# A change to a kernel

A Trainium2 kernel in Tile for eight cores. Each change is traced through the code before it is run; then its result is given, and at the end why.

## The inputs

From the reference program:

~~~python
D_MODEL = 1024
BATCH = 1
SEQ = 512
DEPTH = 1
D_MIX = D_MODEL
MLSTM_WIDTH = D_MIX // 2
MLSTM_HEADS = 4
MLSTM_HEAD_DIM = MLSTM_WIDTH // MLSTM_HEADS
MLSTM_CHUNK = 64
CONV_WIDTH = 4
POOL_WIDTH = D_MIX - MLSTM_WIDTH
POOL_WINDOWS = (2, 4, 8, 16)
POOL_GROUPS = len(POOL_WINDOWS)
POOL_GROUP_DIM = POOL_WIDTH // POOL_GROUPS
N_IN = 4 * MLSTM_WIDTH + 2 * MLSTM_HEADS + POOL_WIDTH
N_EXPERTS = 32
TOP_K = 4
D_FF = D_MODEL
SWIGLU_LIMIT = 7.0
SWIGLU_ALPHA = 1.702
EXPERT_BLOCK = 128
EPS = 1e-5
kernel_name = "hybrid_mlstm_pool_moe_block"
_drawn_inputs = setup_float32
def setup_float32(seed: int = 0) -> dict:
    key = jax.random.key(0)
    ks = jax.random.split(key, 20)
    f32 = jnp.float32
    L_, D, E, F, H = DEPTH, D_MODEL, N_EXPERTS, D_FF, MLSTM_HEADS
    nrm = lambda k, shape, s: jax.random.normal(k, shape, f32) * s
    x = jax.random.normal(ks[0], (BATCH, SEQ, D), f32)
    norm1_g = 1.0 + nrm(ks[1], (L_, D), 0.02)
    w_in = nrm(ks[2], (L_, D, N_IN), D ** -0.5)
    ig_b = nrm(ks[3], (L_, H), 0.1)
    fg_b = jnp.broadcast_to(jnp.linspace(3.0, 6.0, H, dtype=f32), (L_, H)) + nrm(ks[4], (L_, H), 0.1)
    conv_w = nrm(ks[5], (L_, CONV_WIDTH, 2 * MLSTM_WIDTH), CONV_WIDTH ** -0.5)
    head_norm_g = 1.0 + nrm(ks[6], (L_, MLSTM_WIDTH), 0.02)
    pool_w = nrm(ks[7], (L_, POOL_GROUPS, POOL_GROUP_DIM, POOL_GROUP_DIM), POOL_GROUP_DIM ** -0.5)
    pool_scale = 1.0 + nrm(ks[8], (L_, POOL_WIDTH), 0.02)
    w_out = nrm(ks[9], (L_, D_MIX, D), D_MIX ** -0.5)
    norm2_g = 1.0 + nrm(ks[10], (L_, D), 0.02)
    w_router = nrm(ks[11], (L_, D, E), D ** -0.5)
    b_router = nrm(ks[12], (L_, E), 0.01)
    w_gate = nrm(ks[13], (L_, E, D, F), D ** -0.5)
    b_gate = nrm(ks[14], (L_, E, F), 0.01)
    w_up = nrm(ks[15], (L_, E, D, F), D ** -0.5)
    b_up = nrm(ks[16], (L_, E, F), 0.01)
    w_down = nrm(ks[17], (L_, E, F, D), F ** -0.5)
    b_down = nrm(ks[18], (L_, E, D), 0.01)
    normf_g = 1.0 + nrm(ks[19], (D,), 0.02)
    return {"x": x, "norm1_g": norm1_g, "w_in": w_in, "ig_b": ig_b, "fg_b": fg_b,
            "conv_w": conv_w, "head_norm_g": head_norm_g, "pool_w": pool_w,
            "pool_scale": pool_scale, "w_out": w_out, "norm2_g": norm2_g,
            "w_router": w_router, "b_router": b_router, "w_gate": w_gate,
            "b_gate": b_gate, "w_up": w_up, "b_up": b_up, "w_down": w_down,
            "b_down": b_down, "normf_g": normf_g}
def setup_float32(seed=0):
    import zlib
    import numpy as np
    out = dict(_drawn_inputs(seed))
    spreads = {}
    factors = {'ig_b': 64.0,
     'head_norm_g': 2.67,
     'b_router': 2.748,
     'b_gate': 25.351,
     'b_up': 26.509,
     'b_down': 24.212,
     'normf_g': 22.781,
     'pool_scale': 2.836}
    for name, (base, spread) in spreads.items():
        noise = np.random.default_rng([zlib.crc32(name.encode()), seed]).standard_normal(out[name].shape)
        drawn = base * np.exp(spread * noise) if base else spread * noise
        out[name] = __import__('jax').numpy.asarray(drawn.astype(out[name].dtype))
    for name, factor in factors.items():
        out[name] = (out[name] * factor).astype(out[name].dtype)
    return out
def setup_inputs():
    return {k: jnp.asarray(v).astype(jnp.bfloat16) for k, v in setup_float32(0).items()}
~~~

## The kernel

This version passes the check below.

~~~python
import numpy as np
import ml_dtypes
from concourse import bass, mybir
F32 = mybir.dt.float32
BF = mybir.dt.bfloat16
ALU = mybir.AluOpType
ACT = mybir.ActivationFunctionType
GROUP = [list(range(8))]
EPS = 1e-5
CAP = 128
WINDOWS = (2, 4, 8, 16)
def input_shard_spec():
    e8 = ("core_a", "core_b", "hbm")
    h4 = ("core_a", "core_b")
    return {
        "ig_b": (None, h4), "fg_b": (None, h4), "head_norm_g": (None, h4),
        "pool_w": (None, h4, None, None), "pool_scale": (None, h4),
        "w_gate": (None, e8, None, None), "b_gate": (None, e8, None),
        "w_up": (None, e8, None, None), "b_up": (None, e8, None),
        "w_down": (None, e8, None, None),
    }
def _tables():
    i = np.arange(128)
    ident = np.eye(128, dtype=np.float32)
    upper = (i[:, None] <= i[None, :]).astype(np.float32)
    pair = ((i[:, None] % 64) == (i[None, :] % 64)).astype(np.float32)
    ustrict = np.zeros((128, 128), np.float32)
    ustrict[:64, :] = (np.arange(64)[:, None] < (i[None, :] % 64))
    iota = np.broadcast_to(np.arange(1, 129, dtype=np.float32), (128, 128))
    b16 = np.concatenate([ident, upper, pair, ustrict, iota], axis=1).astype(ml_dtypes.bfloat16)
    pools = []
    for w in WINDOWS:
        d = i[None, :] - i[:, None]
        diag = ((d >= 0) & (d < w)) / w - (d == 0)
        dn = (i[None, :] + 128) - i[:, None]
        nxt = ((dn >= 0) & (dn < w)) / w
        cnt = np.minimum(i + 1, w)
        first = ((d >= 0) & (d < w)) / cnt[None, :] - (d == 0)
        hi = first.astype(ml_dtypes.bfloat16)
        lo = (first - hi.astype(np.float64)).astype(ml_dtypes.bfloat16)
        pools.append(np.concatenate([diag.astype(ml_dtypes.bfloat16), nxt.astype(ml_dtypes.bfloat16), hi, lo], axis=1))
    pools = np.stack(pools)
    core = np.zeros((8, 128, 2), np.float32)
    for r in range(8):
        core[r, :, 0] = r % 2
        core[r, :, 1] = 1 - r % 2
    return b16, pools, core
def kernel(tc, ins, outs):
    nc = tc.nc
    ve, sc, pe, gp, sp = nc.vector, nc.scalar, nc.tensor, nc.gpsimd, nc.sync
    out = outs[0][0]
    x = ins["x"][0]
    w_in = ins["w_in"][0]
    b16t, poolt, coret = _tables()
    b16d = nc.inline_tensor(b16t, name="tab_b16")
    poold = nc.inline_tensor(poolt, name="tab_pool")
    cored = nc.inline_tensor(coret, name="tab_core")
    pid = sp.partition_id()
    h = sp.snap(pid // 2)
    pid_g64 = gp.snap(gp.partition_id() * 64)
    pid_v = ve.partition_id()
    h_v = ve.snap(pid_v // 2)
    pid_v4 = ve.snap(pid_v * 4)
    from contextlib import ExitStack
    with ExitStack() as top:
        cp = top.enter_context(tc.sbuf_pool(name="const", bufs=1))
        wp = top.enter_context(tc.sbuf_pool(name="wexp", bufs=8))
        pp = top.enter_context(tc.psum_pool(name="ps", bufs=8))
        def bank(name):
            return pp.tile([128, 512], F32, name=name, tag="ps")
        def bank16(name):
            return pp.tile([128, 1024], BF, name=name, tag="ps")
        c32 = cp.tile([128, 640], F32, name="c32")
        c16 = cp.tile([128, 640], BF, name="c16")
        ones16 = cp.tile([128, 128], BF, name="ones16")
        ident, upper, pair, ones32, maskneg = (c32[:, k * 128:(k + 1) * 128] for k in range(5))
        ident16, upper16, pair16, ustrict, iota = (c16[:, k * 128:(k + 1) * 128] for k in range(5))
        vecs = cp.tile([128, 96], F32, name="vecs")
        g1 = vecs[:, 0:8]
        cq, ck = vecs[:, 8:12], vecs[:, 12:16]
        hng, psc = vecs[:, 16:17], vecs[:, 17:18]
        bg_all, bu_all = vecs[:, 26:58], vecs[:, 58:90]
        core = cp.tile([128, 2], F32, name="core")
        igb = cp.tile([128, 1], BF, name="igb")
        fgb = cp.tile([128, 1], BF, name="fgb")
        mhalf = cp.tile([128, 4], F32, name="mhalf")
        x2b = cp.tile([128, 512], F32, name="x2b")
        gfrow = cp.tile([128, 512], BF, name="gfrow")
        gall = cp.tile([128, 8, 32], BF, name="gall")
        h2all = cp.tile([128, 8, 512], BF, name="h2all")
        junkw = cp.tile([128, 512], BF, name="junkw")
        gp.memset(mhalf[:], -0.5)
        gp.memset(ones32, 1.0)
        gp.memset(junkw[:], 0.0)
        gp.memset(ones16[:], 1.0)
        dummy = cp.tile([1, 1], F32, name="dummy")
        sc.activation(dummy[:], mhalf[0:1, 0:1], ACT.Softplus)
        mix = ExitStack()
        mp = mix.enter_context(tc.sbuf_pool(name="mix", bufs=1))
        mp2 = mix.enter_context(tc.sbuf_pool(name="mix2", bufs=2))
        xh = wp.tile([128, 8, 1024], BF, name="xh", tag="w")
        x_sb = xh[:, 0:4, :]
        hT = xh[:, 4:8, :].rearrange("p a (b t) -> p (a b) t", b=2)
        stage = mp.tile([18, 128], BF, name="stage")
        stage2 = mp.tile([64, 128], BF, name="stage2")
        gst = mp.tile([8, 128], BF, name="gst")
        sp.dma_start(out=c16[:, 0:128], in_=b16d[:, 0:128])
        sp.dma_start(out=x_sb[:, 0, :], in_=x[0:128, :])
        sp.dma_start(out=gst[:], in_=ins["norm1_g"][0].rearrange("(k p) -> k p", p=128))
        for tt in range(1, 4):
            sp.dma_start(out=x_sb[:, tt, :], in_=x[tt * 128:(tt + 1) * 128, :])
        gp.memset(stage[:], 0.0)
        w_vu = mp.tile([128, 8, 258], BF, name="w_vu")
        w_q = mp.tile([128, 8, 128], BF, name="w_q")
        w_k = mp.tile([128, 8, 128], BF, name="w_k")
        w_o = mp.tile([128, 8, 128], BF, name="w_o")
        wg8 = mp.tile([128, 8, 8], BF, name="wg8")
        w_inr = w_in.rearrange("(k p) c -> p k c", p=128)
        sp.dma_start(out=wg8[:], in_=w_inr[:, :, 2048:2056])
        sp.dma_start(out=w_vu[:, :, 0:128], in_=w_inr[:, :, bass.ds(h * 128 + 1024, 128)])
        sp.dma_start(out=w_vu[:, :, 128:256], in_=w_inr[:, :, bass.ds(h * 128 + 2056, 128)])
        sp.dma_start(out=c16[:, 128:640], in_=b16d[:, 128:640])
        sp.dma_start(out=w_k[:], in_=w_inr[:, :, bass.ds(h * 128 + 512, 128)])
        sp.dma_start(out=w_q[:], in_=w_inr[:, :, bass.ds(h * 128, 128)])
        sp.dma_start(out=igb[:], in_=ins["ig_b"][:, :].to_broadcast([128, 1]))
        sp.dma_start(out=fgb[:], in_=ins["fg_b"][:, :].to_broadcast([128, 1]))
        sp.dma_start(out=stage[8:12, :], in_=ins["conv_w"][0][:, bass.ds(h * 128, 128)])
        sp.dma_start(out=stage[12:16, :], in_=ins["conv_w"][0][:, bass.ds(h * 128 + 512, 128)])
        sp.dma_start(out=stage[16:17, :], in_=ins["head_norm_g"][:, :])
        sp.dma_start(out=stage[17:18, :], in_=ins["pool_scale"][:, :])
        sp.dma_start(out=w_o[:], in_=w_inr[:, :, bass.ds(h * 128 + 1536, 128)])
        sp.dma_start(out=core[:], in_=cored[bass.ds(pid, 1), :, :].rearrange("o p c -> (o p) c"))
        bpool = mp.tile([128, 512], BF, name="bpool")
        sp.dma_start(out=bpool[:], in_=poold[bass.ds(h, 1), :, :].rearrange("o p c -> (o p) c"))
        poolw = mp.tile([128, 128], BF, name="poolw")
        sp.dma_start(out=poolw[:], in_=ins["pool_w"][0, 0])
        w_out = wp.tile([128, 8, 1024], BF, name="w_out", tag="w")
        wor = ins["w_out"][0].rearrange("(j h p) n -> j p h n", p=128, j=2)
        w_outv = w_out[:].rearrange("p (h j) n -> p h j n", j=2)
        for j in range(2):
            for hh in range(2):
                sp.dma_start(out=w_outv[:, hh * 2:hh * 2 + 2, j, :], in_=wor[j][:, hh * 2:hh * 2 + 2, :])
        x_mine = mp.tile([128, 512], BF, name="x_mine")
        g2row = mp.tile([128, 512], BF, name="g2row")
        wr16 = mp.tile([128, 8, 32], BF, name="wr16")
        brow = mp.tile([128, 32], BF, name="brow")
        bdn = mp.tile([32, 1024], BF, name="bdn")
        def later(d):
            tc.add_manual_dep(d.ins, norm_done.ins.name, mybir.DependencyInfo(
                mybir.DependencyClass.Sync, mybir.DependencyReason.DATA), reason="norm scale first")
        def small_loads():
            for hf in range(2):
                cols = slice(hf * 512, hf * 512 + 512)
                rows = slice(hf * 64, hf * 64 + 64)
                later(gp.dma_start(out=x_mine[rows, :], in_=x[bass.ds(pid_g64, 64), cols]))
                later(gp.dma_start(out=g2row[rows, :], in_=ins["norm2_g"][0:1, cols].to_broadcast([64, 512])))
                later(gp.dma_start(out=gfrow[rows, :], in_=ins["normf_g"][cols].unsqueeze(0).to_broadcast([64, 512])))
            later(gp.dma_start(out=wr16[:], in_=ins["w_router"][0].rearrange("(k p) e -> p k e", p=128)))
            later(gp.dma_start(out=brow[:], in_=ins["b_router"][:, :].to_broadcast([128, 32])))
            later(gp.dma_start(out=stage2[0:32, :], in_=ins["b_gate"][0].rearrange("e (k p) -> (e k) p", p=128)))
            later(gp.dma_start(out=stage2[32:64, :], in_=ins["b_up"][0].rearrange("e (k p) -> (e k) p", p=128)))
            later(gp.dma_start(out=bdn[:], in_=ins["b_down"][0]))
        W = {}
        stream = []
        def stream_load(dst, src, ahead=4):
            d = sp.dma_start(out=dst, in_=src)
            if len(stream) >= ahead:
                tc.add_manual_dep(d.ins, stream[-ahead].ins.name, mybir.DependencyInfo(
                    mybir.DependencyClass.Sync, mybir.DependencyReason.DATA), reason="few loads in flight")
            stream.append(d)
        for e in range(4):
            for step, nm in enumerate(("w_gate", "w_up", "w_down")):
                t = wp.tile([128, 8, 1024], BF, name=f"{nm}{e}", tag="w")
                W[nm, e] = t
                src = ins[nm][0, e].rearrange("(k p) f -> p k f", p=128)
                if (nm, e) != ("w_down", 3):
                    for k in range(8):
                        if 22 <= e * 24 + step * 8 + k < 30:
                            for hf in range(2):
                                stream_load(t[:, k, hf * 512:hf * 512 + 512], src[:, k, hf * 512:hf * 512 + 512], 5)
                        else:
                            stream_load(t[:, k, :], src[:, k, :])
                else:
                    for q in range(2):
                        for k in range(0, 8, 4):
                            for f in range(2):
                                cs = slice(f * 512 + q * 256, f * 512 + q * 256 + 256)
                                stream_load(t[:, k:k + 4, cs], src[:, k:k + 4, cs])
        pe_order = ExitStack()
        pe_order.enter_context(tc.manual_schedule(engines={mybir.EngineType.PE}))
        gp.tensor_copy(c32[:, 0:384], c16[:, 0:384])
        gp.tensor_scalar(maskneg, upper16, -1.0, 1e30, ALU.add, ALU.mult)
        def warm(n):
            wps = bank("warm")
            for _ in range(n):
                pe.matmul(wps[:], junkw[:, 0:128], junkw[:], start=True, stop=True)
        ss = mp.tile([128, 4], F32, name="ss")
        rs = mp.tile([128, 4], F32, name="rs")
        for tt in range(4):
            tps = bank16("tps")
            for k in range(8):
                pe.transpose(tps[:, k * 128:(k + 1) * 128], x_sb[:, tt, k * 128:(k + 1) * 128], ident16)
            if tt == 0:
                vps = bank16("vps")
                pe.transpose(vps[:, 0:8], gst[:], ident16[0:8, 0:8])
                ve.tensor_copy(vecs[:, 0:8], vps[:, 0:8])
            ve.tensor_tensor(hT[:, :, tt * 128:(tt + 1) * 128], tps[:].rearrange("p (k t) -> p k t", k=8),
                             g1.unsqueeze(2).to_broadcast([128, 8, 128]), ALU.mult)
            junk = mp2.tile([128, 1024], BF, name="junk", tag="th")
            sc.activation(junk[:], x_sb[:, tt, :], ACT.Square, accum_out=ss[:, tt:tt + 1])
            gp.tensor_scalar(ss[:, tt:tt + 1], ss[:, tt:tt + 1], 1.0 / 1024, EPS, ALU.mult, ALU.add)
            norm_done = gp.tensor_tensor(rs[:, tt:tt + 1], ss[:, tt:tt + 1], mhalf[:, 0:1], ALU.pow)
        warm(6)
        ve.tensor_copy(w_vu[:, :, 256:257], wg8[:, :, bass.ds(h_v, 1)])
        ve.tensor_copy(w_vu[:, :, 257:258], wg8[:, :, bass.ds(h_v + 4, 1)])
        vu = mp.tile([128, 4, 260], BF, name="vu")
        gz = mp.tile([128, 2, 4], F32, name="gz")
        gp.memset(vu[:, :, 128:129], 1.0)
        vups = []
        for tt in range(4):
            ps = bank("vups")
            for k in range(8):
                pe.matmul(ps[:, 0:258], hT[:, k, tt * 128:(tt + 1) * 128], w_vu[:, k, :], start=k == 0, stop=k == 7)
            ve.tensor_scalar(gz[:, :, tt:tt + 1], ps[:, 256:258].unsqueeze(2), rs[:, tt:tt + 1], None, ALU.mult)
            vups.append(ps)
        rbp = bank("rbp")
        for tt in range(4):
            pe.matmul(rbp[:, tt * 128:(tt + 1) * 128], rs[:, tt:tt + 1].to_broadcast([128, 128]), ident,
                      start=True, stop=True)
        rb = mp.tile([128, 512], F32, name="rb")
        vps1 = bank16("vps1")
        pe.transpose(vps1[:, 0:18], stage[:], ident16[0:18, 0:18])
        ve.tensor_copy(vecs[:, 8:18], vps1[:, 8:18])
        def proj(w, name):
            ps = bank(name)
            for k in range(8):
                pe.matmul(ps[:], w[:, k, :], hT[:, k, :], start=k == 0, stop=k == 7)
            return ps
        diag = mp.tile([128, 2, 4, 128], BF, name="diag")
        for n, tap in ((1, ck), (0, cq)):
            for j in range(4):
                ve.tensor_scalar(diag[:, n, j, :], ident16, tap[:, j:j + 1], None, ALU.mult)
        pres = {}
        for n, w in ((1, w_k), (0, w_q)):
            pres[n] = mp.tile([128, 515], BF, name=f"pre{n}")
            gp.memset(pres[n][:, 0:3], 0.0)
        zi = mp.tile([128, 4], F32, name="zi")
        nf = mp.tile([128, 4], F32, name="nf")
        nfb = mp.tile([128, 1], F32, name="nfb")
        gp.tensor_scalar(nfb[:], fgb[:], -1.0, None, ALU.mult)
        sc.activation(nf[:], gz[:, 1, :], ACT.Softplus, bias=nfb[:], scale=-1.0)
        ve.tensor_scalar(zi[:], gz[:, 0, :], igb[:], None, ALU.add)
        sc.copy(rb[:], rbp[:])
        for tt in range(4):
            sc.activation(vu[:, tt, :].rearrange("p (a c) -> p a c", a=2)[:, :, 0:128],
                          vups[tt][:, 0:256].rearrange("p (a c) -> p a c", a=2), ACT.Copy, scale=rs[:, tt:tt + 1])
        small_loads()
        kps = proj(w_k, "kps")
        ve.tensor_tensor(pres[1][:, 3:515], kps[:], rb[:], ALU.mult)
        qps_ = proj(w_q, "qps")
        ve.tensor_tensor(pres[0][:, 3:515], qps_[:], rb[:], ALU.mult)
        bps = bank("bps")
        pe.matmul(bps[:, 0:4], upper, nf[:], start=True, stop=False)
        for t0 in range(3):
            pe.matmul(bps[:, t0 + 1:4], ones32, nf[:, t0:t0 + 1].to_broadcast([128, 3 - t0]), start=False, stop=t0 == 2)
        b_sb = mp.tile([128, 4], F32, name="b_sb")
        a_sb = mp.tile([128, 4], F32, name="a_sb")
        ve.tensor_tensor(a_sb[:], zi[:], bps[:, 0:4], ALU.add)
        ve.tensor_copy(b_sb[:], bps[:, 0:4])
        aps = bank("aps")
        pe.transpose(aps[0:4, 0:128], a_sb[:], ident)
        mrow = mp.tile([4, 128], F32, name="mrow")
        negrow = mp.tile([4, 128], F32, name="negrow")
        gp.memset(negrow[:], -1e30)
        ve.tensor_tensor_scan(mrow[:], aps[0:4, 0:128], negrow[:], -1e30, ALU.max, ALU.max)
        def conv(n, s_name):
            cps = bank("cps")
            for j in range(4):
                pe.matmul(cps[:], diag[:, n, j, :], pres[n][:, j:j + 512], start=j == 0, stop=j == 3)
            th = mp2.tile([128, 512], F32, name="th")
            sc.activation(th[:], cps[:], ACT.Tanh, scale=0.5)
            s = mp.tile([128, 512], BF, name=s_name)
            ve.scalar_tensor_tensor(s[:], th[:], 1.0, cps[:], ALU.add, ALU.mult)
            return s
        ks = conv(1, "ks")
        mbp = bank("mbp")
        for tt in range(4):
            pe.matmul(mbp[:, tt * 128:(tt + 1) * 128], ident[0:4, tt:tt + 1].to_broadcast([4, 128]), mrow[:], start=True, stop=True)
        mcol = bank("mcol")
        pe.matmul(mcol[:, 0:4], mrow[:], ident[0:4, 0:4], start=True, stop=True)
        carry = mp.tile([128, 4], F32, name="carry")
        gp.memset(carry[:, 0:1], 0.0)
        for tt in range(3):
            ve.tensor_tensor(carry[:, tt + 1:tt + 2], mbp[:, tt * 128 + 127:tt * 128 + 128], carry[:, tt:tt + 1], ALU.max)
        mb = mp.tile([128, 512], F32, name="mb")
        for tt in range(4):
            ve.tensor_scalar(mb[:, tt * 128:(tt + 1) * 128], mbp[:, tt * 128:(tt + 1) * 128], carry[:, tt:tt + 1], None, ALU.max)
        emm = mp.tile([128, 4], F32, name="emm")
        leps = mp.tile([128, 1], F32, name="leps")
        gp.memset(leps[:], float(np.log(EPS)))
        ve.tensor_tensor(emm[:], mcol[:, 0:4], carry[:], ALU.max)
        ve.tensor_tensor(emm[:], emm[:], b_sb[:], ALU.subtract)
        qs = conv(0, "qs")
        sc.activation(emm[:], emm[:], ACT.Exp, bias=leps[:], scale=-2.0)
        ops = proj(w_o, "ops")
        kscale = 0.25 * 128 ** -0.5
        sb = []
        for st in range(4):
            n = 512 - 128 * st
            em = mp2.tile([128, 512], F32, name="em")
            dm = mp2.tile([128, 128], F32, name="dm")
            ve.tensor_tensor(dm[:], maskneg, mb[:, st * 128:(st + 1) * 128], ALU.subtract)
            sc.activation(em[:, 0:128], dm[:], ACT.Exp, bias=a_sb[:, st:st + 1])
            if n > 128:
                sc.activation(em[:, 128:n], mb[:, (st + 1) * 128:512], ACT.Exp, bias=a_sb[:, st:st + 1], scale=-1.0)
            sps = bank("sps")
            pe.matmul(sps[:, 0:n], ks[:, st * 128:(st + 1) * 128], qs[:, st * 128:512], start=True, stop=True)
            s = mp.tile([128, n], BF, name=f"sb{st}")
            ve.scalar_tensor_tensor(s[:], sps[:, 0:n], kscale, em[:, 0:n], ALU.mult, ALU.mult)
            sb.append(s)
        og = mp.tile([128, 512], F32, name="og")
        ve.tensor_tensor(og[:], ops[:], rb[:], ALU.mult)
        sc.activation(og[:], og[:], ACT.Tanh, scale=0.5)
        hg = mp.tile([128, 1], F32, name="hg")
        ve.tensor_scalar(hg[:], hng, core[:, 1:2], 0.5, ALU.mult, ALU.mult)
        gp.tensor_scalar(og[:], og[:], 1.0, hg[:], ALU.add, ALU.mult)
        plp = bank("plp")
        for tt in range(4):
            sl = plp[:, tt * 128:(tt + 1) * 128]
            if tt == 0:
                pe.matmul(sl, vu[:, 0, 130:258], bpool[:, 256:384], start=True, stop=False)
                pe.matmul(sl, vu[:, 0, 130:258], bpool[:, 384:512], start=False, stop=True)
            else:
                pe.matmul(sl, vu[:, tt, 130:258], bpool[:, 0:128], start=True, stop=False)
                pe.matmul(sl, vu[:, tt - 1, 130:258], bpool[:, 128:256], start=False, stop=True)
        pooled = mp.tile([128, 512], BF, name="pooled")
        sc.copy(pooled[:], plp[:])
        psj = mp.tile([128, 1], F32, name="psj")
        ve.tensor_scalar(psj[:], psc, core[:, 0:1], None, ALU.mult)
        ypj = mp.tile([128, 512], F32, name="ypj")
        mxp = bank("mxp")
        pe.matmul(mxp[:], poolw[:], pooled[:], start=True, stop=True)
        sc.activation(ypj[:], mxp[:], ACT.Copy, scale=psj[:])
        stats = mp.tile([128, 4, 6], F32, name="stats")
        aggr = mp.tile([128, 4, 2], F32, name="aggr")
        dd = mp.tile([128, 4], F32, name="dd")
        tvar = mp.tile([128, 4], F32, name="tvar")
        nums = []
        for pr in range(2):
            nps = bank("nps")
            for i in range(2):
                tt = pr * 2 + i
                for st in range(tt + 1):
                    pe.matmul(nps[:, i * 256:i * 256 + 129], sb[st][:, (tt - st) * 128:(tt - st + 1) * 128],
                              vu[:, st, 0:129], start=st == 0, stop=st == tt)
            nums.append(nps)
            c2 = slice(pr * 2, pr * 2 + 2)
            sc.activation(dd[:, c2], nps[:].rearrange("p (i c) -> p i c", i=2)[:, :, 128], ACT.Square, scale=EPS ** 0.5)
            for i in range(2):
                tt = pr * 2 + i
                ve.bn_stats(stats[:, tt, :], nps[:, i * 256:i * 256 + 128])
            for i in range(2):
                tt = pr * 2 + i
                ve.bn_aggr(aggr[:, tt, :], stats[:, tt, :])
            for i in range(2):
                tt = pr * 2 + i
                ve.scalar_tensor_tensor(tvar[:, tt:tt + 1], dd[:, tt:tt + 1], emm[:, tt:tt + 1], aggr[:, tt, 1:2],
                                        ALU.max, ALU.add)
            gp.tensor_tensor(tvar[:, c2], tvar[:, c2], mhalf[:, 0:2], ALU.pow)
        nb = mp.tile([128, 4], F32, name="nb")
        ysrc = cp.tile([128, 8, 64], BF, name="ysrc")
        ytmp = mp2.tile([128, 512], F32, name="ytmp", tag="th")
        yps = bank16("yps")
        ysf = ysrc[:].rearrange("p s t -> p (s t)")
        for pr in range(2):
            c2 = slice(pr * 2, pr * 2 + 2)
            ve.scalar_tensor_tensor(nb[:, pr * 2 + 1:pr * 2 + 2], aggr[:, pr * 2 + 1, 0:1], -1.0,
                                    tvar[:, pr * 2 + 1:pr * 2 + 2], ALU.mult, ALU.mult)
            for i in range(2):
                tt = pr * 2 + i
                yn = mp2.tile([128, 128], BF, name="yn", bufs=4)
                src = nums[pr][:, i * 256:i * 256 + 128]
                if i == 0:
                    ve.tensor_scalar(yn[:], src, aggr[:, tt, 0:1], tvar[:, tt:tt + 1], ALU.subtract, ALU.mult)
                else:
                    sc.activation(yn[:], src, ACT.Identity, bias=nb[:, tt:tt + 1], scale=tvar[:, tt:tt + 1])
                pe.transpose(yps[:, tt * 128:(tt + 1) * 128], yn[:], ident16)
            hs = slice(pr * 256, pr * 256 + 256)
            ve.tensor_tensor(ytmp[:, hs], yps[:, hs], og[:, hs], ALU.mult)
            ve.tensor_tensor(ysf[:, hs], ytmp[:, hs], ypj[:, hs], ALU.add)
        yT = cp.tile([128, 8, 64], BF, name="yT")
        with tc.collective(replica_groups=GROUP, shared_outs=[yT[:]], sems=1) as cc:
            inc = cc.remote_dma_broadcast_einops(yT[:], ysrc[:], remote_sem=cc.sems[0], rearrange="R p S f -> S p R f")
            cc.wait_inc(cc.sems[0], inc, acquire=[yT[:]])
        xps = bank("xps")
        pe.matmul(xps[:], ident16, x_mine[:], start=True, stop=False)
        vps2 = bank16("vps2")
        pe.transpose(vps2[:, 0:64], stage2[:], ident16[0:64, 0:64])
        ve.tensor_copy(vecs[:, 26:90], vps2[:, 0:64])
        warm(8)
        for r in range(8):
            for hf in range(2):
                pe.matmul(xps[hf * 64:hf * 64 + 64, :], yT[:, r, :], w_out[:, r, hf * 512:hf * 512 + 512],
                          start=False, stop=r == 7)
        junk2 = mp2.tile([128, 512], BF, name="junk2", tag="th")
        ss2 = mp.tile([128, 2], F32, name="ss2")
        xg = mp.tile([128, 512], F32, name="xg")
        xhi = mp.tile([128, 512], BF, name="xhi")
        xlo = mp.tile([128, 512], BF, name="xlo")
        ve.tensor_tensor(xhi[:], xps[:], g2row[:], ALU.mult)
        sc.activation(junk2[:], xps[:], ACT.Square, accum_out=ss2[:, 0:1])
        ve.tensor_tensor(xg[:], xps[:], g2row[:], ALU.mult)
        ve.tensor_tensor(xlo[:], xg[:], xhi[:], ALU.subtract)
        pps = bank("pps")
        pe.matmul(pps[:, 0:1], pair, ss2[:, 0:1], start=True, stop=True)
        ve.tensor_scalar(ss2[:, 1:2], pps[:, 0:1], 1.0 / 1024, EPS, ALU.mult, ALU.add)
        r2 = mp.tile([128, 1], F32, name="r2")
        gp.tensor_tensor(r2[:], ss2[:, 1:2], mhalf[:, 0:1], ALU.pow)
        hsrc = cp.tile([128, 512], BF, name="hsrc")
        xT2 = mp.tile([128, 4, 2, 2, 64], BF, name="xT2")
        warm(3)
        for n, src in enumerate((xhi, xlo)):
            tp = bank16("tx")
            for c in range(4):
                pe.transpose(tp[:, c * 128:(c + 1) * 128], src[:, c * 128:(c + 1) * 128], ident16)
            i_ = tp[:, 0:512].rearrange("p (c f t) -> p c f t", c=4, f=2)
            if n == 0:
                ve.tensor_copy(xT2[:, :, :, 0, :], i_)
            else:
                sc.copy(xT2[:, :, :, 1, :], i_)
        sc.activation(hsrc[:], xg[:], ACT.Copy, scale=r2[:])
        pls = bank("pls")
        for k in range(8):
            pe.matmul(pls[:, 0:32], xT2[:, k % 4, k // 4].rearrange("p n t -> p (n t)"), wr16[:, k, :],
                      start=k == 0, stop=k == 7)
        pl = mp.tile([128, 32], F32, name="pl")
        ve.tensor_copy(pl[:], pls[:, 0:32])
        x2 = mp.tile([128, 512], F32, name="x2")
        sc.copy(x2[:], xps[:])
        lps = bank("lps")
        pe.matmul(lps[:, 0:32], pair, pl[:], start=True, stop=True)
        lg = mp.tile([128, 32], F32, name="lg")
        ve.scalar_tensor_tensor(lg[:], lps[:, 0:32], r2[:], brow[:], ALU.mult, ALU.add)
        mx = mp.tile([128, 8], F32, name="mx")
        ve.max(mx[:], lg[:])
        nm = mp.tile([128, 1], F32, name="nm")
        ve.tensor_scalar(nm[:], mx[:, 0:1], -1.0, None, ALU.mult)
        ex = mp.tile([128, 32], F32, name="ex")
        sc.activation(ex[:], lg[:], ACT.Exp, bias=nm[:])
        ge = mp.tile([128, 32], F32, name="ge")
        gs = mp.tile([128, 1], F32, name="gs")
        ve.scalar_tensor_tensor(ge[:], lg[:], mx[:, 3:4], ex[:], ALU.is_ge, ALU.mult, accum_out=gs[:])
        ve.reciprocal(gs[:], gs[:])
        gsrc = cp.tile([128, 32], BF, name="gsrc")
        ve.tensor_scalar(gsrc[:], ge[:], gs[:], None, ALU.mult)
        with tc.collective(replica_groups=GROUP, shared_outs=[gall[:], h2all[:]], sems=2) as cc:
            inc2 = cc.remote_dma_broadcast_einops(h2all[:], hsrc[:], remote_sem=cc.sems[1], repeat="R p f -> S p R f")
            inc = cc.remote_dma_broadcast_einops(gall[:], gsrc[:], remote_sem=cc.sems[0], repeat="R p f -> S p R f")
            cc.wait_inc(cc.sems[0], inc, acquire=[gall[:]])
            cc.wait_inc(cc.sems[1], inc2, acquire=[h2all[:]])
        warm(6)
        gtp = bank16("gtp")
        pe.transpose(gtp[0:32, 0:64], gsrc[0:64, :], ident16[0:64, 0:64])
        gT = mp.tile([32, 64], BF, name="gT")
        ve.tensor_copy(gT[:], gtp[0:32, 0:64])
        dps = bank("dps")
        for hf in range(2):
            pe.matmul(dps[hf * 64:hf * 64 + 64, :], gT[:], bdn[:, hf * 512:hf * 512 + 512], start=True, stop=True)
        ve.tensor_tensor(x2b[:], x2[:], dps[:], ALU.add)
        warm(6)
        mix.close()
        ep = top.enter_context(tc.sbuf_pool(name="moe", bufs=1, reuse_waits="tile"))
        ep2 = top.enter_context(tc.sbuf_pool(name="moe2", bufs=2, reuse_waits="tile"))
        hhs = [ep.tile([128, 8, 128], BF, name=f"hh{i}") for i in range(2)]
        gbuf = ep.tile([128, 8, 128], BF, name="gbuf")
        ubuf = ep.tile([128, 8, 128], BF, name="ubuf")
        tbuf = ep.tile([128, 8, 128], BF, name="tbuf")
        yT = [ep.tile([128, 8, 128], BF, name=f"yt{i}") for i in range(2)]
        for t in (*hhs, gbuf, ubuf, tbuf, *yT):
            gp.memset(t[:], 0.0)
        gm = ep.tile([128, 8, 4], BF, name="gm")
        mk = ep.tile([128, 8, 4], BF, name="mk")
        qp = ep.tile([128, 8, 4], BF, name="qp")
        ve.tensor_scalar(mk[:], gall[:, :, bass.ds(pid_v4, 4)], 0.0, None, ALU.is_gt)
        qps = bank("qps")
        pe.matmul(qps[:, 0:32], ustrict[0:64, :], mk[0:64].rearrange("p r e -> p (r e)"), start=True, stop=False)
        for r in range(7):
            pe.matmul(qps[:, (r + 1) * 4:32], ones16[0:64, :],
                      mk[0:64, r, :].unsqueeze(1).to_broadcast([64, 7 - r, 4]), start=False, stop=r == 6)
        cps_ = bank("cnt")
        for r in range(8):
            pe.matmul(cps_[0:1, 0:4], ones16[0:64, 0:1], mk[0:64, r, :], start=r == 0, stop=r == 7)
        qraw = ep.tile([128, 32], F32, name="qraw")
        sc.copy(qraw[:], qps[:, 0:32])
        most = ep.tile([1, 2], mybir.dt.int32, name="most")
        ve.reduce_max(most[:, 0:1], cps_[0:1, 0:4], axis=mybir.AxisListType.X)
        cnt = ep.tile([1, 4], mybir.dt.int32, name="cnt")
        ve.tensor_scalar(cnt[:], cps_[0:1, 0:4], 16.0, 128.0, ALU.max, ALU.min)
        ve.scalar_tensor_tensor(qp[:].rearrange("p r e -> p (r e)"), qps[:, 0:32], 1.0,
                                mk[:].rearrange("p r e -> p (r e)"), ALU.add, ALU.mult)
        warm(5)
        ve.tensor_copy(gm[:], gall[:, :, bass.ds(pid_v4, 4)])
        def load_width(eng, kind, e):
            n = nc.values_load(cnt[0:1, e:e + 1], engines=[kind], min_val=16, max_val=128,
                               skip_runtime_bounds_check_because="clamped to 16..128 when it is written")
            row = eng.shape_register(2 * e)
            eng.move_shape([row], [[(1, n)]])
            if eng is pe:
                return row, None
            blk = eng.shape_register(2 * e + 1)
            eng.move_shape([blk], [[(1, n), (128, 4)]])
            return row, blk
        ET = mybir.EngineType
        yes, pts, Ps, xTs, wid = {}, {}, {}, {}, {}
        rsrc = ep.tile([128, 8, 512], BF, name="rsrc")
        rdst = ep.tile([128, 8, 512], BF, name="rdst")
        rsf = rsrc[:].rearrange("p r f -> p (r f)")
        hsrcs = [rsf[:, q * 2048:q * 2048 + 2048].rearrange("p (r f) -> p r f", r=8) for q in range(2)]
        h2f = h2all[:].rearrange("p r f -> p (r f)")
        hdsts = [h2f[:, q * 2048:q * 2048 + 2048].rearrange("p (r f) -> p r f", r=8) for q in range(2)]
        def combine(es, owners):
            for s in owners:
                cps = bank("comb")
                for n, e in enumerate(es):
                    for hf in range(2):
                        pe.matmul(cps[hf * 64:hf * 64 + 64, :], pts[e][:, s * 64:(s + 1) * 64],
                                  yes[e][:, hf * 512:hf * 512 + 512], start=n == 0, stop=n == len(es) - 1)
                if s % 2 == 0:
                    ve.tensor_copy(rsrc[:, s, :], cps[:])
                else:
                    sc.copy(rsrc[:, s, :], cps[:])
        def gather(e):
            P = ep2.tile([128, 8, 128], BF, name="P")
            ve.tensor_tensor(P[:], iota.unsqueeze(1).to_broadcast([128, 8, 128]),
                             qp[:, :, e:e + 1].to_broadcast([128, 8, 128]), ALU.is_equal)
            wa = load_width(sc, ET.Activation, e)
            wv = load_width(ve, ET.DVE, e)
            pa, pb = bank("pa"), bank("pb")
            for c in range(4):
                cs = slice(c * 128, c * 128 + 128)
                for r in range(8):
                    pe.matmul(pa[:, cs], h2all[0:64, r, cs], P[0:64, r, :], start=r == 0, stop=r == 7)
                    pe.matmul(pb[:, cs], h2all[64:128, r, cs], P[64:128, r, :], start=r == 0, stop=r == 7)
            wid[e] = (load_width(pe, ET.PE, e)[0], wa, wv)
            xT = ep2.tile([128, 8, 128], BF, name="xT")
            ve.tensor_copy(xT[:, 0:4, :].shape_from_register(wv[1]),
                           pa[:].rearrange("p (k c) -> p k c", k=4).shape_from_register(wv[1]))
            sc.activation(xT[:, 4:8, :].shape_from_register(wa[1]),
                          pb[:].rearrange("p (k c) -> p k c", k=4).shape_from_register(wa[1]), ACT.Copy)
            Ps[e], xTs[e] = P, xT
        def wide(ps, wname, e, rhs):
            w = wid[e][0]
            for f in range(4):
                F = ps[1] * 4 + f
                for k in range(8):
                    pe.matmul(ps[0][:, f * 128:(f + 1) * 128].shape_from_register(w),
                              W[wname, e][:, k, F * 128:(F + 1) * 128],
                              rhs[:, k, :].shape_from_register(w), start=k == 0, stop=k == 7)
        def ffn_gate(e):
            xT = xTs[e]
            w, wa, wv = wid[e]
            for b in range(2):
                blk = slice(b * 4, b * 4 + 4)
                gps = bank("gps")
                wide((gps, b), "w_gate", e, xT)
                for f in range(4):
                    F = b * 4 + f
                    sc.activation(gbuf[:, F, :].shape_from_register(wa[0]),
                                  gps[:, f * 128:(f + 1) * 128].shape_from_register(wa[0]), ACT.Identity,
                                  bias=bg_all[:, e * 8 + F:e * 8 + F + 1])
                ve.tensor_scalar(gbuf[:, blk, :], gbuf[:, blk, :], 7.0, None, ALU.min)
                sc.activation(tbuf[:, blk, :].shape_from_register(wa[1]), gbuf[:, blk, :].shape_from_register(wa[1]),
                              ACT.Tanh, scale=0.851)
                ve.scalar_tensor_tensor(gbuf[:, blk, :], tbuf[:, blk, :], 1.0, gbuf[:, blk, :], ALU.add, ALU.mult)
        def ffn_up(e):
            xT, hh = xTs[e], hhs[e % 2]
            w, wa, wv = wid[e]
            for b in range(2):
                blk = slice(b * 4, b * 4 + 4)
                ups = bank("ups")
                wide((ups, b), "w_up", e, xT)
                for f in range(4):
                    F = b * 4 + f
                    sc.activation(ubuf[:, F, :].shape_from_register(wa[0]),
                                  ups[:, f * 128:(f + 1) * 128].shape_from_register(wa[0]), ACT.Identity,
                                  bias=bu_all[:, e * 8 + F:e * 8 + F + 1])
                ve.tensor_scalar(ubuf[:, blk, :], ubuf[:, blk, :], 7.0, -7.0, ALU.min, ALU.max)
                ve.scalar_tensor_tensor(hh[:, blk, :], ubuf[:, blk, :], 1.0, gbuf[:, blk, :], ALU.add, ALU.mult)
        def scatter_setup(e):
            P = Ps[e]
            gcp = bank("gcp")
            for r in range(8):
                pe.matmul(gcp[:, 0:1], P[0:64, r, :], gm[0:64, r, e:e + 1], start=r == 0, stop=r == 7)
            gc = ep2.tile([128, 1], F32, name="gc")
            ve.tensor_scalar(gc[:], gcp[:, 0:1], 0.5, None, ALU.mult)
            ptp = bank16("ptp")
            for r in range(8):
                pe.transpose(ptp[:, r * 64:(r + 1) * 64], P[0:64, r, :], ident16[0:64, 0:64])
            pt = ep.tile([128, 512], BF, name=f"pt{e}")
            sc.copy(pt[:], ptp[:, 0:512])
            pts[e] = pt
            return gc
        def down(e, gc):
            w, wa, wv = wid[e]
            t = yT[e % 2]
            for b in range(2):
                yps = bank("yps")
                wide((yps, b), "w_down", e, hhs[e % 2])
                src = yps[:].rearrange("p (k c) -> p k c", k=4)
                if b == 0:
                    ve.tensor_copy(t[:, 0:4, :].shape_from_register(wv[1]), src.shape_from_register(wv[1]))
                else:
                    sc.activation(t[:, 4:8, :].shape_from_register(wa[1]), src.shape_from_register(wa[1]), ACT.Copy)
            return t
        def rows(e, t, gc):
            y = ep.tile([128, 1024], BF, name=f"y{e}")
            tp = bank16("ytp")
            for F in range(8):
                pe.transpose(tp[:, F * 128:(F + 1) * 128], t[:, F, :], ident16)
            ve.tensor_scalar(y[:, 0:512], tp[:, 0:512], gc[:], None, ALU.mult)
            sc.activation(y[:, 512:1024], tp[:, 512:1024], ACT.Copy, scale=gc[:])
            yes[e] = y
        def down_half(e, q):
            w, wa, wv = wid[e]
            yps = bank("yq")
            for i, D in enumerate((2 * q, 2 * q + 1, 2 * q + 4, 2 * q + 5)):
                for k in range(8):
                    pe.matmul(yps[:, i * 128:i * 128 + 128].shape_from_register(w),
                              W["w_down", e][:, k, D * 128:(D + 1) * 128],
                              hhs[e % 2][:, k, :].shape_from_register(w), start=k == 0, stop=k == 7)
            t = yT[e % 2][:, q * 4:q * 4 + 4, :]
            src = yps[:].rearrange("p (k c) -> p k c", k=4)
            if q == 0:
                ve.tensor_copy(t.shape_from_register(wv[1]), src.shape_from_register(wv[1]))
            else:
                sc.activation(t.shape_from_register(wa[1]), src.shape_from_register(wa[1]), ACT.Copy)
        def rows_half(e, gc, q):
            yq = ep.tile([128, 2, 256], BF, name=f"yq{q}")
            tp = bank16("ytq")
            for i in range(4):
                pe.transpose(tp[:, i * 128:(i + 1) * 128], yT[e % 2][:, q * 4 + i, :], ident16)
            ve.tensor_scalar(yq[:, 0, :], tp[:, 0:256], gc[:], None, ALU.mult)
            sc.activation(yq[:, 1, :], tp[:, 256:512], ACT.Copy, scale=gc[:])
            return yq
        def combine_half(e, yq, q):
            for s2 in range(4):
                cps = bank("combh")
                for i in range(2):
                    s = s2 * 2 + i
                    for hf in range(2):
                        pe.matmul(cps[hf * 64:hf * 64 + 64, i * 256:i * 256 + 256], pts[e][:, s * 64:(s + 1) * 64],
                                  yq[:, hf, :], start=True, stop=True)
                dst = hsrcs[q][:, s2 * 2:s2 * 2 + 2, :].rearrange("p s f -> p (s f)")
                if s2 % 2 == 0:
                    ve.tensor_copy(dst, cps[:])
                else:
                    sc.copy(dst, cps[:])
        def overflow():
            n = nc.values_load(most[0:1, 0:1], min_val=0, max_val=512,
                               skip_runtime_bounds_check_because="a count of 512 tokens")
            with tc.If(n > CAP):
                qn = ep.tile([128, 8, 4], F32, name="qn")
                qnf = qn[:].rearrange("p r e -> p (r e)")
                ve.scalar_tensor_tensor(qnf, qraw[:], 1.0, mk[:].rearrange("p r e -> p (r e)"), ALU.add, ALU.mult)
                P, xT, hh, pt, y, gc = Ps[3], xTs[3], hhs[0], pts[0], yes[0], gcs
                wt = [wp.tile([128, 8, 1024], BF, name=f"wo{i}", tag="w") for i in range(3)]
                with tc.For_i(1, (n + (CAP - 1)) // CAP, 1):
                    ve.tensor_scalar(qnf, qnf, float(-CAP), None, ALU.add)
                    for e in range(4):
                        for t, nm in zip(wt, ("w_gate", "w_up", "w_down")):
                            sp.dma_start(out=t[:], in_=ins[nm][0, e].rearrange("(k p) f -> p k f", p=128))
                        ve.tensor_tensor(P[:], iota.unsqueeze(1).to_broadcast([128, 8, 128]),
                                         qn[:, :, e:e + 1].to_broadcast([128, 8, 128]), ALU.is_equal)
                        ve.tensor_scalar(P[:, :, CAP:128], P[:, :, CAP:128], 0.0, None, ALU.mult) if CAP < 128 else None
                        gcp = bank("ogc")
                        for r in range(8):
                            pe.matmul(gcp[:, 0:1], P[0:64, r, :], gm[0:64, r, e:e + 1], start=r == 0, stop=r == 7)
                        ve.tensor_scalar(gc[:], gcp[:, 0:1], 0.5, None, ALU.mult)
                        ptp = bank16("optp")
                        for r in range(8):
                            pe.transpose(ptp[:, r * 64:(r + 1) * 64], P[0:64, r, :], ident16[0:64, 0:64])
                        sc.copy(pt[:], ptp[:, 0:512])
                        for half in range(2):
                            pa = bank("opa")
                            rw = slice(half * 64, half * 64 + 64)
                            for c in range(4):
                                cs = slice(c * 128, c * 128 + 128)
                                for r in range(8):
                                    pe.matmul(pa[:, cs], h2all[rw, r, cs], P[rw, r, :], start=r == 0, stop=r == 7)
                            ve.tensor_copy(xT[:, half * 4:half * 4 + 4, :], pa[:].rearrange("p (k c) -> p k c", k=4))
                        for b in range(2):
                            blk = slice(b * 4, b * 4 + 4)
                            for w, t, bias in ((wt[0], gbuf, bg_all), (wt[1], ubuf, bu_all)):
                                ps = bank("ogu")
                                for f in range(4):
                                    F = b * 4 + f
                                    for k in range(8):
                                        pe.matmul(ps[:, f * 128:(f + 1) * 128], w[:, k, F * 128:(F + 1) * 128],
                                                  xT[:, k, :], start=k == 0, stop=k == 7)
                                for f in range(4):
                                    F = b * 4 + f
                                    sc.activation(t[:, F, :], ps[:, f * 128:(f + 1) * 128], ACT.Identity,
                                                  bias=bias[:, e * 8 + F:e * 8 + F + 1])
                            ve.tensor_scalar(gbuf[:, blk, :], gbuf[:, blk, :], 7.0, None, ALU.min)
                            sc.activation(tbuf[:, blk, :], gbuf[:, blk, :], ACT.Tanh, scale=0.851)
                            ve.scalar_tensor_tensor(gbuf[:, blk, :], tbuf[:, blk, :], 1.0, gbuf[:, blk, :],
                                                    ALU.add, ALU.mult)
                            ve.tensor_scalar(ubuf[:, blk, :], ubuf[:, blk, :], 7.0, -7.0, ALU.min, ALU.max)
                            ve.scalar_tensor_tensor(hh[:, blk, :], ubuf[:, blk, :], 1.0, gbuf[:, blk, :],
                                                    ALU.add, ALU.mult)
                        for b in range(2):
                            ps = bank("oy")
                            for k in range(8):
                                pe.matmul(ps[:], hh[:, k, :], wt[2][:, k, b * 512:b * 512 + 512],
                                          start=k == 0, stop=k == 7)
                            ve.tensor_scalar(y[:, b * 512:b * 512 + 512], ps[:], gc[:], None, ALU.mult)
                        for s in range(8):
                            ps = bank("oc")
                            for hf in range(2):
                                pe.matmul(ps[hf * 64:hf * 64 + 64, :], pt[:, s * 64:(s + 1) * 64],
                                          y[:, hf * 512:hf * 512 + 512], start=True, stop=True)
                            ve.tensor_tensor(rsrc[:, s, :], rsrc[:, s, :], ps[:], ALU.add)
        gcs = ep.tile([128, 1], F32, name="gcs")
        gather(0)
        pend = None
        for e in range(3):
            ffn_gate(e)
            ffn_up(e)
            if pend is not None:
                rows(*pend)
            gc = scatter_setup(e)
            gather(e + 1)
            pend = (e, down(e, gc), gc)
        gc = scatter_setup(3)
        rows(*pend)
        with tc.collective(replica_groups=GROUP, shared_outs=[rdst[:], *hdsts], sems=3) as cc:
            incs = []
            def send(dst, src):
                sem = cc.sems[len(incs)]
                incs.append((sem, cc.remote_dma_broadcast_einops(dst, src, remote_sem=sem,
                                                                 rearrange="R p S f -> S p R f"), dst))
            combine((0, 1, 2), range(4))
            ffn_gate(3)
            ffn_up(3)
            combine((0, 1, 2), range(4, 8))
            overflow()
            send(rdst[:], rsrc[:])
            for q in range(2):
                down_half(3, q)
            yqs = [rows_half(3, gc, q) for q in range(2)]
            for q in range(2):
                combine_half(3, yqs[q], q)
                send(hdsts[q], hsrcs[q])
            for sem, inc, dst in incs:
                cc.wait_inc(sem, inc, acquire=[dst])
        fpss = [bank("fpsa"), bank("fpsb")]
        for q in range(2):
            for r in range(8):
                pe.matmul(fpss[q][:, 0:256], ident16, rdst[:, r, q * 256:q * 256 + 256], start=r == 0, stop=False)
        fin = ep.tile([128, 512], F32, name="fin")
        fg = ep.tile([128, 512], F32, name="fg")
        junk3 = ep.tile([128, 512], BF, name="junk3")
        ss3 = ep.tile([128, 4], F32, name="ss3")
        pps2 = bank("pps2")
        for q in range(2):
            cs = slice(q * 256, q * 256 + 256)
            for r in range(8):
                pe.matmul(fpss[q][:, 0:256], ident16, hdsts[q][:, r, :], start=False, stop=r == 7)
            ve.tensor_tensor(fin[:, cs], fpss[q][:, 0:256], x2b[:, cs], ALU.add)
            sc.activation(junk3[:, cs], fin[:, cs], ACT.Square, accum_out=ss3[:, q:q + 1])
            ve.tensor_tensor(fg[:, cs], fin[:, cs], gfrow[:, cs], ALU.mult)
        for q in range(2):
            pe.matmul(pps2[:, 0:1], pair, ss3[:, q:q + 1], start=q == 0, stop=q == 1)
        ve.tensor_scalar(ss3[:, 2:3], pps2[:, 0:1], 1.0 / 1024, EPS, ALU.mult, ALU.add)
        r3 = ep.tile([128, 1], F32, name="r3")
        gp.tensor_tensor(r3[:], ss3[:, 2:3], mhalf[:, 0:1], ALU.pow)
        osrc = ep.tile([128, 512], BF, name="osrc")
        ve.tensor_scalar(osrc[:, 0:256], fg[:, 0:256], r3[:], None, ALU.mult)
        sc.activation(osrc[:, 256:512], fg[:, 256:512], ACT.Copy, scale=r3[:])
        odst = rdst
        with tc.collective(replica_groups=GROUP, shared_outs=[odst[:]], sems=1) as cc:
            inc = cc.remote_dma_broadcast_einops(odst[:], osrc[:], remote_sem=cc.sems[0], repeat="R p f -> S p R f")
            cc.wait_inc(cc.sems[0], inc, acquire=[odst[:]])
        outv = out.rearrange("(r t) (f d) -> f t r d", t=64, f=2)
        sp.dma_start(out=outv[0], in_=odst[0:64])
        sc.dma_start(out=outv[1], in_=odst[64:128])
        pe_order.close()
~~~

## The check

Each version is built for the chip and then run in the instruction-level simulator with its race detector on. The run must end, and the outputs must be finite and agree with the reference within bounds. A version can fail by a data race, a semaphore race, a deadlock, NaN or inf, wrong values, a read of memory that it has not written, or a refusal by the build. The simulator fills memory that was never written with NaN and refuses most reads of bytes that still belong to an earlier tile. Tile gives a tile its slot at its first write; tiles of one tag take their slots in the order in which the code first writes them, while other ready work may be reordered; a deadlock over slots is found when the kernel is built.

## Change 1, to the kernel above

~~~diff
--- before.py
+++ after.py
@@ -7,7 +7,7 @@
 ACT = mybir.ActivationFunctionType
 GROUP = [list(range(8))]
 EPS = 1e-5
-CAP = 128
+CAP = 48
 WINDOWS = (2, 4, 8, 16)
 def input_shard_spec():
     e8 = ("core_a", "core_b", "hbm")
@@ -26,7 +26,7 @@
     pair = ((i[:, None] % 64) == (i[None, :] % 64)).astype(np.float32)
     ustrict = np.zeros((128, 128), np.float32)
     ustrict[:64, :] = (np.arange(64)[:, None] < (i[None, :] % 64))
-    iota = np.broadcast_to(np.arange(1, 129, dtype=np.float32), (128, 128))
+    iota = np.arange(1, 129, dtype=np.float32); iota[CAP:] = -1; iota = np.broadcast_to(iota, (128, 128))
     b16 = np.concatenate([ident, upper, pair, ustrict, iota], axis=1).astype(ml_dtypes.bfloat16)
     pools = []
     for w in WINDOWS:
@@ -495,7 +495,7 @@
         most = ep.tile([1, 2], mybir.dt.int32, name="most")
         ve.reduce_max(most[:, 0:1], cps_[0:1, 0:4], axis=mybir.AxisListType.X)
         cnt = ep.tile([1, 4], mybir.dt.int32, name="cnt")
-        ve.tensor_scalar(cnt[:], cps_[0:1, 0:4], 16.0, 128.0, ALU.max, ALU.min)
+        ve.tensor_scalar(cnt[:], cps_[0:1, 0:4], 16.0, float(CAP), ALU.max, ALU.min)
         ve.scalar_tensor_tensor(qp[:].rearrange("p r e -> p (r e)"), qps[:, 0:32], 1.0,
                                 mk[:].rearrange("p r e -> p (r e)"), ALU.add, ALU.mult)
         warm(5)
@@ -671,7 +671,6 @@
                             sp.dma_start(out=t[:], in_=ins[nm][0, e].rearrange("(k p) f -> p k f", p=128))
                         ve.tensor_tensor(P[:], iota.unsqueeze(1).to_broadcast([128, 8, 128]),
                                          qn[:, :, e:e + 1].to_broadcast([128, 8, 128]), ALU.is_equal)
-                        ve.tensor_scalar(P[:, :, CAP:128], P[:, :, CAP:128], 0.0, None, ALU.mult) if CAP < 128 else None
                         gcp = bank("ogc")
                         for r in range(8):
                             pe.matmul(gcp[:, 0:1], P[0:64, r, :], gm[0:64, r, e:e + 1], start=r == 0, stop=r == 7)
~~~

### Trace

1. Hunks in diff order.
 - `CAP = 128` becomes 48. This feeds the table, the clamp, and, in `overflow`, the `If` test, the trip count and the subtraction.
 - `iota` in `_tables`: entries 1..48 stay, and entries at positions 48..127 become -1. It lands in `c16[:, 512:640]`.
 - `cnt` upper clamp goes from 128.0 to `float(CAP)` = 48.
 - In `overflow`, the line that multiplied `P[:, :, CAP:128]` by 0.0 is removed. No allocation, PSUM bank, tag or semaphore is named differently.

2. Table. `iota[CAP:] = -1` runs on a fresh `np.arange` array, before `broadcast_to` makes it read-only, so the assignment is legal. The values -1 and 1..48 are exact in bfloat16. The width stays 128, so `c16` and its loads are unchanged.

3. First pass in `gather(e)`. `P` compares `iota` with `qp`. `qp` is (exclusive prefix + 1) * mk, so an unselected token holds 0 and a selected one holds its rank from 1. Can 0 or a rank equal -1? No: every `qp` is at least 0. Columns 48..127 of `P` are therefore zero, and ranks above 48 match no column. The first pass handles ranks 1..48.

4. Clamp. A count of 64 gives `cnt` = 48, and a count of 10 gives 16. `values_load` declares 16..128, so 48 is inside. Shaped writes now cover at most 48 columns per 128 block. Are the unwritten tails read? `ve.tensor_scalar(gbuf[:, blk, :], ...)`, the `hh` product and the transposes in `rows` read all 128 columns. `for t in (*hhs, gbuf, ubuf, tbuf, *yT): gp.memset(t[:], 0.0)` wrote them. `xT` is not memset, but `wide` reads it only through the same width `w`. No NaN arises there.

5. Is the overflow body entered? `most` is the unclamped maximum over four experts, and `with tc.If(n > CAP)` asks for more than 48. Routing is 512 tokens times 4 over 32 experts, a mean of 64, so at least some core, and probably every one, enters. For n = 80, (80 + 47) // 48 = 2 and `For_i(1, 2, 1)` makes one trip; for n = 100, 147 // 48 = 3 and there are two trips. The divisor is no longer a power of two; the printed lines do not show how the builder lowers that, and the Trainium skill does not say.

6. Buffers used in the body. `Ps[3]` was last read by `scatter_setup(3)`, `xTs[3]` by `ffn_gate(3)` and `ffn_up(3)`, and `hhs[0]` by `down(2, ...)`. `pts[0]` and `yes[0]` were last read by `combine((0, 1, 2), ...)`. All of these precede `overflow()` in the code, and Tile tracks them. Still needed later are `hhs[1]`, `pts[3]`, the outer `gc` and `W["w_down", 3]`; the body writes `hhs[0]`, `pts[0]`, `gcs` and fresh `wt` tiles. `send(rdst[:], rsrc[:])` comes after the additions to `rsrc`. No clobber is visible.

7. Values of `qn` in the body. It starts as the same ranks as `qp`, in fp32. First trip: `ve.tensor_scalar(qnf, qnf, float(-CAP), None, ALU.add)`. Unselected gives -48; rank 1 gives -47; rank 46 gives -2; rank 47 gives -1; rank 48 gives 0; rank 49 gives 1; rank 96 gives 48. Does any of these meet the filler -1? Rank 47 does. `ALU.is_equal` against `iota` then yields 1 at columns 48..127 for that token: 80 ones. On a second trip rank 95 gives 95 - 96 = -1, with the same effect. The removed line was what zeroed exactly those columns.

8. Following those 80 ones. `gcp` gives each such column the token's gate. The `opa` matmuls copy its row into 80 columns of `xT`. The body runs at full width with no shape register, so `hh` holds 80 equal columns and `y` 80 equal rows scaled by the gate. `pt`, copied from the transposed `P`, has the token's column set in 80 rows. The `oc` matmul sums them, and `rsrc[:, s, :]` gains 80 extra copies of that expert output, on top of the correct one from the first pass.

9. Extent. Each expert with at least 47 tokens, on a core that enters, spoils one token, and a second where 95 are reached on a two-trip core. With a mean of 64 that is some 30 rows of 512, each dominated by one expert's 81-fold contribution. The final norm rescales such a row but keeps its wrong direction. The numbers stay finite: bfloat16 holds them easily.

10. Forecast. The certain fault is the collision of filler -1 with rank 47 after subtracting 48, which gives finite wrong rows. The non-power-of-two division and the overflow path itself remain lesser risks of a refusal or hang. Wrong values are expected.

Verdict before the run: it gives wrong values (chance of passing: 5 in 100).

### Result

The version failed with a data race.

~~~text
concourse.bass_interp.WorkerRaceCondition: Worker process crashed during simulation: 1 (exit code 1), 3 (exit code 1), 4 (exit code 1), 5 (exit code 1), 6 (exit code 1), 7 (exit code 1), 8 (exit code 1)
Worker 1 raised bass_rust.RaceCondition: Multi-core race on h2all_120: prior op issued by core 0, current op issued by core 1 (detected on core 0)
WRITE(h2all_120) without proper synchronization with prior op READ(h2all_120) which is core 0 PE instruction #4137, but this WRITE is only synchronized with core 0 PE instructions through #2104.
Prior Instruction I-6276 :  PE Ldweights in=[dt.bfloat16@h2all_120_set+256:[[4096, 64], [1, 128]]] tile_size=(64, 128) tile_position=(0, 0)  layer=timed_kernel
Current Instruction I-3640 :  PL RemoteDMABroadcastHostgenTriggerAnt wait:S[Activation_88]>=205 out=[dt.bfloat16@h2all_120_set:[[4096, 128], [1, 2048]]] in=[dt.bfloat16@rsrc_836_set:[[4096, 128], [1, 2048]]] contiguous_bytes=512 remote_sem=105 remote_sem_name=collective_4_88 local_sem_update=SyncUpdate(sync_type='semaphore', id=131, ant_name='DMAHOSTGEN3_88', update_mode='sem-add-imm', update_value=16, update_reg=None) src_stride_d=512 src_stride_i=262144 src_stride_j=0 dst_stride_s=512 dst_stride_i=262144 dst_stride_j=0 dim_i=128 dim_j=1 dst_shared=False cce=0 cce_dtype=0 replica_group_size=8 [cut]
Prior Instruction Traceback:
File "kernel.py", line 745, in kernel
overflow()
File "kernel.py", line 688, in overflow
pe.matmul(pa[:, cs], h2all[rw, r, cs], P[rw, r, :], start=r == 0, stop=r == 7)
Current Instruction Traceback:
File "kernel.py", line 752, in kernel
send(hdsts[q], hsrcs[q])
File "kernel.py", line 739, in send
incs.append((s
~~~

## Trying a fix

Core 1's Pool send I-3640, `send(hdsts[q], hsrcs[q])`, writes `h2all` on core 0, ordered only after core 0's PE instructions through #2104. It races with core 0's PE #4137, an `opa` weight load of `h2all` in `overflow`. The message is cut inside its last traceback. `hdsts` are views of `h2all` and are listed in `shared_outs`. The collective opens before `overflow()`, so its readiness likely covers only the `gather` reads. `CAP = 48` makes the overflow body run and exposes that order. A repair can place the overflow reads before the collective opens; fresh destinations would cost another 8 KiB per partition. Separately, step 7's collision of rank 47 with filler -1 stands: the filler must be a value that no `qn` reaches, such as 1024.

~~~diff
--- before.py
+++ after.py
@@ -27,5 +27,5 @@
     ustrict = np.zeros((128, 128), np.float32)
     ustrict[:64, :] = (np.arange(64)[:, None] < (i[None, :] % 64))
-    iota = np.arange(1, 129, dtype=np.float32); iota[CAP:] = -1; iota = np.broadcast_to(iota, (128, 128))
+    iota = np.arange(1, 129, dtype=np.float32); iota[CAP:] = 1024; iota = np.broadcast_to(iota, (128, 128))
     b16 = np.concatenate([ident, upper, pair, ustrict, iota], axis=1).astype(ml_dtypes.bfloat16)
     pools = []
@@ -733,4 +733,9 @@
         gc = scatter_setup(3)
         rows(*pend)
+        combine((0, 1, 2), range(4))
+        ffn_gate(3)
+        ffn_up(3)
+        combine((0, 1, 2), range(4, 8))
+        overflow()
         with tc.collective(replica_groups=GROUP, shared_outs=[rdst[:], *hdsts], sems=3) as cc:
             incs = []
@@ -739,9 +744,4 @@
                 incs.append((sem, cc.remote_dma_broadcast_einops(dst, src, remote_sem=sem,
                                                                  rearrange="R p S f -> S p R f"), dst))
-            combine((0, 1, 2), range(4))
-            ffn_gate(3)
-            ffn_up(3)
-            combine((0, 1, 2), range(4, 8))
-            overflow()
             send(rdst[:], rsrc[:])
             for q in range(2):
~~~

Each core now opens the collective after its last overflow read of `h2all`, so peers' sends wait for it. The moved lines keep their order and contain no exchange between cores, so no cyclic wait arises. Ranks stay at or below 512, and 1024 is exact in bfloat16, so filler columns match nothing. No tile or bank is added. The remaining risk is a second fault in the overflow path, which the race may have hidden. Chance of passing: 80 in 100.

The patched version passed the check.

The pass confirms that the reads of `h2all` in the overflow body and the peers' sends are now ordered, with `CAP = 48` kept; the patched version was not run on a chip. This cures the fault. It gives up an early opening: readiness for `rdst` too now waits for the combines, the last gate and up steps and `overflow()`. The change of filler to 1024 was not tested alone.

## Why change 1 failed

The rule that decides the case is that a peer's write must be ordered after the receiver's last read of the bytes, and it comes from the message. `cc.wait_inc` could not supply that order: it comes after all sends and by default holds no engine.

Before the change, `CAP = 128` likely left the branch untaken, so these reads never ran. The original would still have the race for `n` above 128 (not run).

On a chip harm is possible too, by the printed code: each core's `n` sets its branch and trips, so a core that skips or ends early can overwrite rows that a slower core still reads.

The trace in hindsight. Step 6 went wrong in its close, "No clobber is visible". Its sentence "All of these precede `overflow()` in the code, and Tile tracks them" holds for the local buffers that it lists. But it listed buffers that the body uses as scratch and left out `h2all`, which the body reads and the peers write. Tracking on one core does not by itself order a peer's write against reads that stand after the opening of the collective and before the `cc.wait_inc` that acquires the buffer.

The line `hdsts = [h2f[:, q * 2048:q * 2048 + 2048]...` and `shared_outs=[rdst[:], *hdsts]` standing before `overflow()` would have shown it.

Step 5 rightly had the body entered, and its division did build. The collision in steps 7 to 9 recounts correctly: 47 - 48 = -1 against 80 filler columns. It is a likely second fault, never run to the outputs, since the race stopped the run first and the patched version changed the filler together with the order. Step 10 ranked this later fault first, and its lesser risks, a refusal or a hang, named no race.

To carry over. When a changed threshold makes a dormant branch inside a collective run, list the branch's reads as well as its writes, and check whether any belongs to a `shared_outs` buffer that peers may already fill.
